# A change to a kernel

A Trainium2 kernel in raw Bass. Each change is traced through the code before it is run; then its result is given, and at the end why.

## The inputs

From the reference program:

~~~python
D_MODEL = 1024
BATCH = 1
SEQ = 256
DEPTH = 1
DEC_BATCH = 8
DEC_SEQ = 8
PAST_LEN = 256
PAGE_SIZE = 128
PLE_DIM = 256
BRANCH_WIDTH = D_MODEL
A_WIDTH = BRANCH_WIDTH
A_GROUPS = 4
A_GROUP_WIDTH = A_WIDTH // A_GROUPS
CHUNK = 128
N_HEADS = 16
HEAD_DIM = BRANCH_WIDTH // N_HEADS
N_KV_HEADS = 4
HEADS_PER_KV = N_HEADS // N_KV_HEADS
CMP_LEN = 32
CMP_STRIDE = 16
CMP_HIDDEN = 256
SEL_LEN = 64
SEL_TOP = 16
SEL_QBLOCK = 64
WINDOW = 512
WIN_QBLOCK = 128
N_BUCKETS = 32
MAX_DISTANCE = 128
N_GROUPS = 4
EXPERTS_PER_GROUP = 8
N_EXPERTS = N_GROUPS * EXPERTS_PER_GROUP
TOP_K = 2
D_EXPERT = 512
MOE_BLOCK = 128
N_KV_SLOTS = 6
N_CACHE_SLOTS = 4
KV_COLS = N_KV_SLOTS * N_KV_HEADS * HEAD_DIM
NSA_GATE_COLS = 3 * N_HEADS
MERGE_GATE_COLS = 2 * D_MODEL
SPLIT_POINTS = (A_WIDTH, 2 * A_WIDTH, 2 * A_WIDTH + BRANCH_WIDTH,
                2 * A_WIDTH + BRANCH_WIDTH + KV_COLS,
                2 * A_WIDTH + BRANCH_WIDTH + KV_COLS + NSA_GATE_COLS)
EPS = 1e-6
NEG = -1e30
~~~

The reference program's inputs, by name, type and shape:

~~~text
x_prompt: float32 [1, 256, 1024]
x_sample: float32 [8, 8, 1024]
cache_kv: float32 [1, 21, 128, 4, 4, 64]
state_win_kv: float32 [1, 8, 256, 2, 4, 64]
page_table: int32 [8, 2]
p_prompt: float32 [1, 1, 256, 256]
p_sample: float32 [1, 8, 8, 256]
rel_bias: float32 [32, 16]
norm_mix: float32 [1, 1024]
w_in: float32 [1, 1024, 6704]
v_norm: float32 [1, 1024]
w_spatial: float32 [1, 4, 128, 128]
b_spatial: float32 [1, 4, 128]
pe_cmp: float32 [1, 2, 32, 64]
w_phi1: float32 [1, 2, 2048, 256]
w_phi2: float32 [1, 2, 256, 64]
w_branch: float32 [1, 2, 1024, 1024]
w_out: float32 [1, 1024, 1024]
norm_ffn: float32 [1, 1024]
w_router_group: float32 [1, 1024, 4]
b_router_group: float32 [1, 4]
w_router_expert: float32 [1, 1024, 32]
b_router_expert: float32 [1, 32]
w_exp_gate: float32 [1, 32, 1024, 512]
w_exp_up: float32 [1, 32, 1024, 512]
w_exp_down: float32 [1, 32, 512, 1024]
norm_ple: float32 [1, 1024]
w_ple_gate: float32 [1, 1024, 1024]
w_ple_proj: float32 [1, 256, 1024]
final_norm: float32 [1024]
~~~

## The kernel

This version passes the check below. Parts that the changes do not touch are left out, as marked.

~~~python
from contextlib import ExitStack
import numpy as np
import concourse.bass as bass
from concourse import mybir
F32 = mybir.dt.float32
I32 = mybir.dt.int32
U32 = mybir.dt.uint32
ALU = mybir.AluOpType
ACT = mybir.ActivationFunctionType
AX = mybir.AxisListType
D = 1024
KT = D // 128
NP, NS, NB = 256, 64, 8
NQ = NS // NB
N = NP + NS
PAST = 256
H, G, HPG, DH = 16, 4, 4, 64
NC = 15
NSEQ = 1 + NB
XROWS = G * NSEQ + 1
BUCKETS, MAX_DISTANCE = 32, 128
MAXD = PAST + NQ - 1
TABN = MAXD + 1 + 127
NE, EPG, NG, DE = 32, 8, 4, 512
SLOTS = 64
EXTRA = N // SLOTS - 1
MORE = N - SLOTS
EPS = 1e-6
NEG = -1e30
TILES = ((0, 128), (128, 128), (256, 64))
EXPERT_SLOTS = ((5, 6, 0), (1, 2, 7), (3, 4, 8))
STORED = NE - 3
COPIES = 16
CU, CV_, CQ, CKV, CGN, CGM = 0, 1024, 2048, 3072, 4608, 4656
K_ID, K_UP, K_BLK, K_REP, K_IOTA, K_E, K_VALID, K_ROW, K_HALF = 0, 128, 256, 320, 384, 704, 736, 737, 743
K_ALL = 744
NOWHERE = 8192.0
# ... lines 38 to 75 left out
    before, jobs = jobs, []
# ... lines 77 to 96 left out
    between = [(("v", c, t), 1 + (t == 2)) for c in range(2) for t in range(3)][1:] + [(("gm", m), 1) for m in range(2 * KT)]
# ... lines 98 to 110 left out
    def assign(some, banks):
        for n, (name, releases) in enumerate(some):
            bank = banks[n % len(banks)]
            full[bank] += 1
            plan[name] = (bank, full[bank], read[bank], read[bank] + releases)
            read[bank] += releases
# ... lines 117 to 125 left out
def ring_plan():
    e = [(("kv", 0), 0, ("kv", 0, 2)), (("kv", 1), 1, ("kv", 1, 2)), (("kv", 2), 2, ("kv", 2, 2)),
         (("w1", 0), 3, ("h1", 0, 1, 0)), (("w1", 1), 0, ("h1", 1, 1, 0)),
         (("q", 0), 1, ("q", 3)), (("q", 1), 2, ("q", 7)),
         (("v", 0), 3, ("v", 0, 2)), (("v", 1), 0, ("v", 1, 2)),
         (("gm", 0), 1, ("gm", 3)), (("gm", 1), 2, ("gm", 7)), (("gm", 2), 3, ("gm", 11)), (("gm", 3), 0, ("gm", 15)),
         (("u", 0), 1, ("u", 3)), (("u", 1), 2, ("u", 7)),
         (("br", 0, 0), 3, ("br", 0, 3)), (("br", 0, 1), 0, ("br", 0, 7)),
         (("br", 1, 0), 1, ("br", 1, 3)), (("br", 1, 1), 2, ("br", 1, 7)),
         (("xo", 0), 3, ("xo", 0, 1)), (("xo", 1), 4, ("xo", 1, 1))]
    return e
def build(nc, x_prompt, x_sample, cache_kv, state_win_kv, page_table, p_prompt, p_sample, rel_bias,
# ... lines 138 to 145 left out
    def at(ap, offset, pattern):
        return bass.AP(tensor=ap.tensor, offset=offset, ap=pattern)
    with ExitStack() as ctx:
        def sb(name, shape, dt=F32):
            return ctx.enter_context(nc.sbuf_tensor(name, shape, dt))
        def sem(name):
            return ctx.enter_context(nc.semaphore(name))
        def scratch(name, shape, dt=F32):
            return nc.dram_tensor(name, shape, dt, kind="Internal").ap()
        ps = ctx.enter_context(nc.psum_tensor("ps", [128, 8, 512], F32))
# ... lines 156 to 189 left out
        slots = [ring[:, s, :] for s in range(4)] + [late[:, s, :] for s in range(2)]
# ... lines 191 to 205 left out
        xe = [reg_x[:, 5120 + 512 * i:5632 + 512 * i].rearrange("p (k n) -> p k n", k=KT) for i in range(2)]
# ... lines 207 to 270 left out
        chunk_in = [sem(f"chunk_in{i}") for i in range(9)]
# ... lines 272 to 295 left out
        sel_ready, gathered, xe_ready, up_done, silu_done, sg_ready, turned, he_ready, down_done, ye_ready, ye_out = (
# ... lines 297 to 299 left out
            [sem(f"ye_out{i}") for i in range(2)])
        ov = {n: sem("more_" + n) for n in ("chunks", "sel", "gathered", "xg", "xg_turned", "xe", "up", "silu", "sg", "turned", "he",
                                            "down", "ye", "added_rows", "stored", "out", "rows", "added")}
        rows_back = [sem(f"rows_back{i}") for i in range(3)]
        gain_f_in, x2_done, y_done = sem("gain_f_in"), sem("x2_done"), sem("y_done")
        act_chain, dve_chain, page_in = sem("act_chain"), sem("dve_chain"), sem("page_in")
        gain_e_in = sem("gain_e_in")
        half_done, early_in, x1_back = sem("half_done"), sem("early_in"), sem("x1_back")
        blank, blanked, row_put, row_in = sem("blank"), sem("blanked"), sem("row_put"), sem("row_in")
        engines = ExitStack()
        block = engines.enter_context(nc.Block())
        def filled(eng, job):
            bank, full, _, _ = plan[job]
            eng.wait_ge(bank_full[bank], full)
            return ps[:, bank, :]
        def release(ins, job):
            ins.then_inc(bank_read[plan[job][0]], 1)
        def evacuated(eng, job):
            bank, _, _, read = plan[job]
            eng.wait_ge(bank_read[bank], read)
        def pieces(name):
            return 4 if name[0:2] == ("br", 1) else 1
        def chunk_count(chunk):
            seen = [0] * 9
            for name, slot, _ in ring_entries:
                seen[slot] += 16 * pieces(name)
                if name == chunk:
                    return slot, seen[slot]
            raise KeyError(chunk)
        def chunk(eng, name):
            slot, count = chunk_count(name)
            eng.wait_ge(chunk_in[slot], count)
            return slots[slot]
        uses = [sum(pieces(name) * (slot == s) for name, slot, _ in ring_entries) for s in range(9)]
        hist = cache_kv[0].rearrange("a (t l) s g d -> a t l (s g) d", l=2)
        @block.sync
        def _(sp):
# ... lines 337 to 344 left out
                sources[("q", c)] = win[:, :, CQ + 512 * c:CQ + 512 * c + 512]
                sources[("v", c)] = win[:, :, CV_ + 512 * c:CV_ + 512 * c + 512]
                sources[("u", c)] = win[:, :, CU + 512 * c:CU + 512 * c + 512]
                sources[("w1", c)] = w_phi1[0, c].rearrange("(j p) n -> p j n", p=128)
                sources[("xo", c)] = w_out[0].rearrange("(k p) n -> p k n", p=128)[:, :, 512 * c:512 * c + 512]
                sources[("br", 0, c)] = w_branch[0, 0].rearrange("(k p) n -> p k n", p=128)[:, :, 512 * c:512 * c + 512]
            for c in range(4):
                sources[("gm", c)] = win[:, :, CGM + 512 * c:CGM + 512 * c + 512]
            def load_history(b):
                for half in range(2):
                    page = sp.value_load(page_sb[0:1, 2 * b + half:2 * b + half + 1], min_val=0, max_val=n_pages - 1)
                    src = hist[bass.ds(page, 1)].rearrange("a t l s d -> (a t) l s d")
                    sp.dma_start(cst_in[b][64 * half:64 * half + 64].rearrange("p l a d -> p l (a d)"),
                                 src[:, :, 0:8, :].rearrange("t l a d -> t l (a d)")).then_inc(hist_in[b], 16)
            exp_src = (w_exp_gate, w_exp_up, w_exp_down)
            def load_weights(e, j, slot):
                src = exp_src[j][0, bass.ds(e, 1)].rearrange("a (p m) n -> p (a m n)", p=128)
                sp.dma_start(slots[slot], src).then_inc(chunk_in[slot], 16)
            def load_matrix(e, j):
                slot = EXPERT_SLOTS[e][j]
                filled(sp, {0: ("br", 0, 7), 1: ("br", 1, 3), 2: ("br", 1, 7), 3: ("xo", 0, 1), 4: ("xo", 1, 1), 5: ("mx", 7),
                            6: ("mx", 7), 7: ("br", 1, 7), 8: ("router", 1)}[slot])
                if slot == 6:
                    evacuated(sp, ("mx", 7))
                    sp.wait_ge(v_out, 16)
                load_weights(e, j, slot)
            before = {}
            for name, slot, job in ring_entries:
                if name == ("xo", 0):
                    load_matrix(0, 0)
                    load_matrix(0, 1)
                if name == ("kv", 1):
                    sp.dma_start(cst[:, K_UP:K_ALL], consts[:, K_UP:K_ALL]).then_inc(cst_sem, 16)
                    sp.dma_start(hot_sb, hot).then_inc(table_in, 16)
                    sp.dma_start(rel_sb[0:BUCKETS, :], rel_bias).then_inc(table_in, 16)
                    sp.dma_start(wgn[:, :, :], w_in[0].rearrange("(k p) n -> p k n", p=128)[:, :, CGN:CGN + 48]).then_inc(small_w, 16)
                if name == ("w1", 1):
                    sp.wait_ge(page_in, 16)
                    for b in range(NB):
                        load_history(b)
                    sp.dma_start(w2[:, :, :, :], w_phi2[0].rearrange("k (h p) d -> p k h d", p=128)).then_inc(w2_in, 16)
                if name == ("v", 0):
                    sp.dma_start(wr[:, :, 0:4], w_router_group[0].rearrange("(k p) n -> p k n", p=128)).then_inc(br_in, 16)
                    sp.dma_start(wr[:, :, 8:40], w_router_expert[0].rearrange("(k p) n -> p k n", p=128)).then_inc(br_in, 16)
                    sp.dma_start(biasr[:, 0:4], at(b_router_group, 0, [[0, 128], [1, 4]])).then_inc(br_in, 16)
                    sp.dma_start(biasr[:, 8:40], at(b_router_expert, 0, [[0, 128], [1, 32]])).then_inc(br_in, 16)
                if slot in before:
                    filled(sp, before[slot])
                elif slot == 4:
                    filled(sp, ("br", 0, 7))
                before[slot] = job
                if name[0:2] == ("br", 1):
                    rows_r = w_branch[0, 1].rearrange("(a r h d) n -> r d a h n", a=2, r=2, h=4)
                    for a in range(2):
                        for r in range(2):
                            sp.dma_start(slots[slot][64 * r:64 * r + 64, 2048 * a:2048 * a + 2048].rearrange("p (h n) -> p h n", h=4),
                                         rows_r[r, :, a, :, 512 * name[2]:512 * name[2] + 512]).then_inc(chunk_in[slot], 16)
                    continue
                src = sources[name]
                k, n = src.shape[1], src.shape[2]
                sp.dma_start(slots[slot][:, 0:k * n].rearrange("p (k n) -> p k n", k=k), src).then_inc(chunk_in[slot], 16)
            load_matrix(0, 2)
            load_matrix(1, 0)
            load_matrix(1, 1)
            filled(sp, ("br", 1, 7))
            for k in range(2):
                sp.dma_start(w_proj[k], w_ple_proj[0, 128 * k:128 * k + 128, :]).then_inc(pp_in, 16)
            load_matrix(2, 0)
            load_matrix(2, 1)
            load_matrix(2, 2)
            sp.wait_ge(blanked, 96)
            sp.wait_ge(xn_dve, 3)
            sp.wait_ge(xn_act, 1)
            down_1 = w_exp_down[0, 1].rearrange("(p m) n -> p (m n)", p=128)
            sp.dma_start(x[:, :, :].rearrange("p t n -> p (t n)"), down_1[:, 0:3072]).then_inc(early_in, 16)
            sp.dma_start(spare[3], down_1[:, 3072:4096]).then_inc(early_in, 16)
            for t in range(2):
                for c in range(2):
                    evacuated(sp, ("pp", c, t))
                sp.dma_start(pp_rows[128 * t:128 * t + 128, :], pp_rows_sb[t]).then_inc(pp_out, 16)
            evacuated(sp, ("pp", 2))
            sp.dma_start(pp_rows[NP:N, :].rearrange("r (c n) -> c r n", c=2), pp_rows_sb[2]).then_inc(pp_out, 16)
            def load_next(e, p):
                sp.wait_ge(up_done, e - 2)
                load_weights(e, 0, EXPERT_SLOTS[p][0])
                load_weights(e, 1, EXPERT_SLOTS[p][1])
            def load_down(e, p):
                sp.wait_ge(down_done, e - 2)
                load_weights(e, 2, EXPERT_SLOTS[p][2])
            for part, (done, sems) in enumerate(((half_done, [early_in] * 2), (up_done, [chunk_in[slot] for slot in EXPERT_SLOTS[0][0:2]]))):
                sp.wait_ge(done, 1)
                for j in range(2):
                    src = exp_src[j][0, 3].rearrange("(p m) n -> p (m n)", p=128)
                    cols_ = slice(2048 * part, 2048 * part + 2048)
                    sp.dma_start(slots[EXPERT_SLOTS[0][j]][:, cols_], src[:, cols_]).then_inc(sems[j], 16)
            sp.wait_ge(pp_out, 48)
            with sp.Fori(1, 10) as i:
                for p in range(3):
                    load_next(i * 3 + p + 1, (p + 1) % 3)
                    load_down(i * 3 + p, p)
            load_next(31, 1)
            load_down(30, 0)
            load_down(31, 1)
            for c in range(2):
                if c == 0:
                    sp.wait_ge(up_done, NE - 1)
                else:
                    sp.wait_ge(down_done, NE - 1)
                src = w_ple_gate[0].rearrange("(k p) n -> p k n", p=128)[:, :, 512 * c:512 * c + 512]
                sp.dma_start(w_pg[c], src).then_inc(pg_in[c], 16)
            for t, (t0, rows) in enumerate(TILES):
                sp.dma_start(pp[0:rows, t, :], pp_rows[t0:t0 + rows, :]).then_inc(pp_in, 16)
            sp.wait_ge(ranked, 1)
            most = sp.value_load(route[:, :].bitcast(I32)[0:1, 1019:1020], min_val=0, max_val=N)
            with sp.If(most > SLOTS):
                sp.wait_ge(down_done, NE)
                with sp.Fori(0, NE) as e:
                    sp.wait_ge(ov["down"], e * EXTRA + 1)
                    for j in range(3):
                        src = exp_src[j][0, bass.ds(e, 1)].rearrange("a (p m) n -> p (a m n)", p=128)
                        sp.dma_start(slots[(1, 2, 7)[j]], src).then_inc(ov["chunks"], 16)
                sp.wait_ge(ov["down"], NE * EXTRA + 1)
        @block.tensor
        def _(pe):
            def begin(job):
                bank, _, read, _ = plan[job]
                if read:
                    pe.wait_ge(bank_read[bank], read)
                return ps[:, bank, :]
            def finish(ins, job):
                ins.then_inc(bank_full[plan[job][0]], 1)
            def x_part(k, t):
                t0, rows = TILES[t]
                out = begin(("hT", k)) if t == 0 else ps[:, plan[("hT", k)][0], :]
                return pe.transpose(out[:, t0:t0 + rows], x[0:rows, t, 128 * k:128 * k + 128], ident[0:rows, 0:rows])
            def by_channel(job, w, m, moving, moving_job=None):
                out = begin(job)
                for k in range(KT):
                    if moving_job:
                        evacuated(pe, (moving_job, k))
                    last = pe.matmul(out[:, 0:N], w[:, k, 128 * m:128 * m + 128], moving[:, k, :],
                                     start=(k == 0), stop=(k == KT - 1))
                finish(last, job)
            def turned_tile(t):
                t0, rows = TILES[t]
                for half in range(2):
                    pe.wait_ge(x2_done, 2 * t + half + 1)
                    out = begin(("hT3", t, half))
                    for k in range(4):
                        c0 = 512 * half + 128 * k
                        last = pe.transpose(out[:, rows * k:rows * k + rows], x[0:rows, t, c0:c0 + 128], ident[0:rows, 0:rows])
                    finish(last, ("hT3", t, half))
            def projected(c, t):
                out = begin(("pp", c, t))
                for k in range(2):
                    last = pe.matmul(out, pT[:, k, 128 * t:128 * t + 128], w_proj[k][:, 512 * c:512 * c + 512],
                                     start=(k == 0), stop=(k == 1))
                finish(last, ("pp", c, t))
            def projected_sample():
                out = begin(("pp", 2))
                for k in range(2):
                    for c in range(2):
                        last = pe.matmul(out[64 * c:64 * c + 64, :], pT[:, k, NP:N], w_proj[k][:, 512 * c:512 * c + 512],
                                         start=(k == 0), stop=(k == 1))
                finish(last, ("pp", 2))
            def gated(c, t):
                for half in range(2):
                    evacuated(pe, ("hT3", t, half))
                pe.wait_ge(pg_in[c], 16)
                by_token(("pg", c, t), hT, w_pg[c], t)
            def combine(i, buf):
# ... lines 516 to 526 left out
                return last
            def by_token(job, stationary, w, t, n_k=KT, cols_=slice(0, 512)):
                t0, rows = TILES[t]
                out = begin(job)
                for k in range(n_k):
                    if rows == 64 and n_k == KT:
                        last = two_halves(out, stationary[:, k, t0:t0 + rows], w[:, k, cols_], k)
                    else:
                        last = pe.matmul(out[0:rows, 0:512], stationary[:, k, t0:t0 + rows], w[:, k, cols_],
                                         start=(k == 0), stop=(k == n_k - 1))
                finish(last, job)
            def two_halves(out, lhs, rhs, k):
                for half in range(2):
                    last = pe.matmul(out[64 * half:64 * half + 64, 0:256], lhs, rhs[:, 256 * half:256 * half + 256],
                                     start=(k == 0), stop=(k == KT - 1))
                return last
            def chunk_k(name, k=8):
                return chunk(pe, name)[:, 0:4096].rearrange("p (k n) -> p k n", k=k)
# ... lines 545 to 725 left out
            def unit(i):
                j, qt = i // 2, i % 2
                return j, j // 4, j % 4, qt, 128 * (qt + 1)
            def gm_parts(first, count):
                for n in range(first, first + count):
                    c, m, k = n // 32, n // 8, n % 8
                    if n % 32 == 0:
                        chunk(pe, ("gm", c))
                    if k == 0:
                        begin(("gm", m))
                    c0 = 512 * k + 128 * (m % 4)
                    ins = pe.matmul(ps[:, plan[("gm", m)][0], 0:N], slots[chunk_count(("gm", c))[0]][:, c0:c0 + 128],
                                    hT[:, k, :], start=(k == 0), stop=(k == 7))
                    if k == 7:
                        finish(ins, ("gm", m))
            def u_parts(first, count):
                for n in range(first, first + count):
                    m, k = n // 8, n % 8
                    if n == 0:
                        chunk(pe, ("u", 0))
                    if k == 0:
                        begin(("u", m))
                    c0 = 512 * k + 128 * m
                    ins = pe.matmul(ps[:, plan[("u", m)][0], 0:N], slots[chunk_count(("u", 0))[0]][:, c0:c0 + 128],
                                    hT[:, k, :], start=(k == 0), stop=(k == 7))
                    if k == 7:
                        finish(ins, ("u", m))
# ... lines 753 to 796 left out
            def turn_sample(c):
                evacuated(pe, ("os", c))
                out = begin(("ot", c))
                finish(pe.transpose(out[0:DH, 0:128], o_rows[c % 2], ident), ("ot", c))
# ... lines 801 to 916 left out
            def turned_half(t, half):
                t0, rows = TILES[t]
                pe.wait_ge(x1_done, 2 * (0, 2, 1)[t] + half + 1)
                out = begin(("hT2", t, half))
                for k in range(4):
                    c0 = 512 * half + 128 * k
                    last = pe.transpose(out[:, rows * k:rows * k + rows], x[0:rows, t, c0:c0 + 128], ident[0:rows, 0:rows])
                finish(last, ("hT2", t, half))
            def routed(t, half):
                t0, rows = TILES[t]
                evacuated(pe, ("hT2", t, half))
                if half == 0:
                    begin(("router", t))
                out = ps[:, plan[("router", t)][0], :]
                for k in range(4 * half, 4 * half + 4):
                    last = pe.matmul(out[0:rows, 0:40], hT[:, k, t0:t0 + rows], wr[:, k, :],
                                     start=(k == 0), stop=(k == KT - 1))
                if half == 1:
                    finish(last, ("router", t))
# ... lines 936 to 974 left out
            def gather(bufs, out, s_ready, count, s_done):
                pe.wait_ge(s_ready, count)
                for t in range(2):
                    for c in range(2):
                        pe.matmul(out[64 * c:64 * c + 64, :], bufs[:, t, :], xn2[:, t, 512 * c:512 * c + 512],
                                  start=(t == 0), stop=False)
                for c in range(2):
                    c0 = 512 * c
                    pe.matmul(out[64 * c:64 * c + 64, 0:256], bufs[0:64, 2, :], xn2[0:64, 2, c0:c0 + 256], start=False, stop=True)
                    last = pe.matmul(ps[64 * c:64 * c + 64, 6, 256:512], bufs[64:128, 2, :], xn2[64:128, 2, c0 + 256:c0 + 512],
                                     start=True, stop=True)
                last.then_inc(s_done, 1)
            def turn_rows(s_ready, count, s_done, bank=7):
                pe.wait_ge(s_ready, count)
                for m in range(4):
                    last = pe.transpose(ps[:, bank, 128 * m:128 * m + 128], xg[:, 128 * m:128 * m + 128], ident)
                last.then_inc(s_done, 1)
            def turn_sel(i, bank):
                pe.wait_ge(selw_ready, i + 1)
                for t, (t0, rows) in enumerate(TILES):
                    last = pe.transpose(ps[:, bank, t0:t0 + rows], selw[0:rows, t, :], ident[0:rows, 0:rows])
                last.then_inc(sel_turned, 1)
            def gate_up(w_gate, w_up, xb, out, halfway=None):
                ws_ = [w.rearrange("p (k n) -> p k n", k=8) for w in (w_gate, w_up)]
                for k in range(KT):
                    for part in range(2):
                        last = pe.matmul(out[64 * part:64 * part + 64, :], xb[:, k, :], ws_[part][:, k, :],
                                         start=(k == 0), stop=(k == KT - 1))
                    if halfway is not None and k == 3:
                        last.then_inc(halfway, 1)
                return last
            def turn(out):
                for m in range(4):
                    last = pe.matmul(out[:, SLOTS * m:SLOTS * m + SLOTS], sg[:, 128 * m:128 * m + 128],
                                     ident[64:128, 64:128], start=True, stop=True)
                return last
            def turn_once(out):
                for m in range(4):
                    last = pe.transpose(out[:, SLOTS * m:SLOTS * m + SLOTS], sg[:, 128 * m:128 * m + 128], ident[64:128, 64:128])
                return last
            def rows_of(slot):
                return [slots[slot][:, 1024 * m:1024 * m + 1024] for m in range(4)]
            def down(w, hb, out, rows=(0, 1, 2, 3), sg_count=None):
                for m in rows:
                    for c in range(2):
                        if (m, c) == (3, 1) and sg_count is not None:
                            pe.wait_ge(sg_ready, sg_count)
                        last = pe.matmul(out[64 * c:64 * c + 64, :], hb[:, m, :], w[m][:, 512 * c:512 * c + 512],
                                         start=(m == 0), stop=(m == 3))
                return last
            projected(0, 1)
            for bank in (0, 6, 7):
                pe.wait_ge(bank_read[bank], plan["expert loop"][bank])
            pe.wait_ge(xn_dve, 3)
            pe.wait_ge(xn_act, 1)
            gather(sel[0], ps[:, 0, :], sel_ready, 1, gathered)
            projected(1, 1)
            pe.wait_ge(xg_added, 1)
            turn_rows(xg_ready, 1, xg_turned)
            projected_sample()
            for bank in range(1, 6):
                pe.wait_ge(bank_read[bank], plan["expert loop"][bank])
            def expert(i, p, keep=None):
                e, par, turn_no = i * 6 + p, p % 2, i * 2 + p // 3 + 1
                w_gate, w_up = EXPERT_SLOTS[p % 3][0:2]
                first, last_one = keep == -1, keep == 3
                if keep is not None and keep >= 2:
                    pe.wait_ge(selT_ready, keep - 1)
                pe.wait_ge(xe_ready, e + 1)
                for slot in (w_gate, w_up):
                    pe.wait_ge(chunk_in[slot], (turn_no + uses[slot]) * 16)
                if first:
                    gate_up(slots[w_gate], slots[w_up], xe[par], ps[:, 2 + par, :], half_done).then_inc(up_done, 1)
                else:
                    if keep == -2:
                        pe.wait_ge(early_in, 64)
                    gate_up(slots[w_gate], slots[w_up], xe[par], ps[:, 2 + par, :]).then_inc(up_done, 1)
                if not first:
                    w_down = before_spare_down() if keep == -3 else before_down(i, p)
                if not last_one:
                    gather(sel[1 - par], ps[:, 1 - par, :], sel_ready, e + 2, gathered)
                if not first:
                    down(w_down, he[1 - par], ps[:, 5 - par, :], (0, 1))
                if not last_one:
                    pe.wait_ge(xg_added, e + 2)
                    turn_rows(xg_ready, e + 2, xg_turned)
                if first:
                    pe.wait_ge(sg_ready, 1)
                else:
                    down(w_down, he[1 - par], ps[:, 5 - par, :], (2, 3), e + 1).then_inc(down_done, 1)
                turn_once(ps[:, 6, :]).then_inc(turned, 1)
                if keep in (0, 1, 2):
                    turn_sel(keep, 2 + par)
            def before_down(i, p):
                e, turn_no = i * 6 + p - 1, i * 2 + (p - 1) // 3 + 1
                pe.wait_ge(he_ready, e + 1)
                pe.wait_ge(ye_ready, e + 1)
                slot = EXPERT_SLOTS[(p - 1) % 3][2]
                if (p - 1) % 3 == 1:
                    turn_no = turn_no - 1
                pe.wait_ge(chunk_in[slot], (turn_no + uses[slot]) * 16)
                return rows_of(slot)
            def before_spare_down():
                pe.wait_ge(he_ready, 2)
                pe.wait_ge(ye_ready, 2)
                pe.wait_ge(early_in, 64)
                return spare
            pe.wait_ge(ranked, 1)
            most = pe.value_load(route[:, :].bitcast(I32)[0:1, 1019:1020], min_val=0, max_val=N)
            for p in range(6):
                expert(0, p, {0: -1, 2: -3, 3: -2}.get(p))
            with pe.Fori(1, 4) as i:
                for p in range(6):
                    expert(i, p)
            for e in range(24, NE):
                expert(e // 6, e % 6, e - STORED + 1 if e >= STORED - 1 else None)
            pe.wait_ge(selT_ready, 3)
            combine(0, ye[1]).then_inc(combined, 1)
            down(before_down(NE // 6, NE % 6), he[1], ps[:, 5, :]).then_inc(down_done, 1)
            pe.wait_ge(ye_ready, NE + 1)
            combine(1, ye[0]).then_inc(combined, 1)
            def last_stage():
                pe.wait_ge(ye_ready, NE + 2)
                combine(2, ye[1])
                turned_tile(0)
                gated(0, 0)
                turned_tile(1)
                turned_tile(2)
                gated(1, 0)
                gated(0, 1)
                gated(1, 1)
                gated(0, 2)
                gated(1, 2)
            with pe.If(most <= SLOTS):
                last_stage()
            with pe.Else():
                pe.sem_inc(ov["down"], 1)
                pe.wait_ge(ye_ready, NE + 2)
                with pe.Fori(0, NE) as e:
                    for blk in range(EXTRA):
# ... lines 1115 to 1119 left out
                        if blk == 0:
                            pe.wait_ge(ov["chunks"], (e + 1) * 48)
                        pe.wait_ge(ov["xe"], n)
                        gate_up(slots[1], slots[2], xe[0], ps[:, 4, :]).then_inc(ov["up"], 1)
                        pe.wait_ge(ov["sg"], n)
                        turn(ps[:, 6, :]).then_inc(ov["turned"], 1)
# ... lines 1126 to 1130 left out
        def _(act):
            chain = [0]
            def link(ins):
                chain[0] += 1
                ins.then_inc(act_chain, 1)
                act.wait_ge(act_chain, chain[0])
            act.dma_start(cst[:, 0:K_UP], consts[:, 0:K_UP]).then_inc(ident_in, 16)
            for n, src in enumerate((norm_mix, norm_ffn, norm_ple)):
                act.dma_start(rows56[8 * n:8 * n + 8, :], src.rearrange("a (k p) -> (a k) p", p=128)).then_inc(rows_in, 16)
            act.dma_start(rows56[24:56, :], pe_cmp[0].rearrange("k (j l) d -> (k j) (l d)", l=2)).then_inc(rows_in, 16)
            def squares(n, src, junk, tile_ready=None):
                act.wait_ge(stat_init, 1)
                for t, (_, rows) in enumerate(TILES):
                    if tile_ready:
                        tile_ready(t)
                    act.activation(junk[0:rows, t, :], src[t][0:rows, :], ACT.Square,
                                   accum_out=stat[0:rows, n, 0, t:t + 1]).then_inc(sq_done, 1)
                act.wait_ge(var_ready, n + 1)
                act.activation(stat[:, n, 2, :], stat[:, n, 1, :], ACT.Sqrt).then_inc(rms_ready, 1)
            def load_sqrt(n):
                act.wait_ge(stat_init, 1)
                link(act.activation(stat[:, n, 2, :], stat[:, 4 if n == 0 else n, 0, :], ACT.Sqrt))
# ... lines 1153 to 1203 left out
            def copy_v(n):
                c, t = n // 3, n % 3
                rows = TILES[t][1]
                src = filled(act, ("v", c, t))
                if t == 2:
                    for half in range(2):
                        c0 = 512 * c + 256 * half
                        release(act.activation(v[t][0:64, c0:c0 + 256], src[64 * half:64 * half + 64, 0:256], ACT.Copy), ("v", c, t))
                else:
                    release(act.activation(v[t][0:rows, 512 * c:512 * c + 512], src[0:rows, :], ACT.Copy), ("v", c, t))
# ... lines 1214 to 1222 left out
            def copy_gm(m):
                src = filled(act, ("gm", m))
                release(act.activation(gmT[m // KT][:, m % KT, :], src[:, 0:N], ACT.Copy), ("gm", m))
# ... lines 1226 to 1285 left out
            def square_row_sums(t):
                rows = TILES[t][1]
                act.wait_ge(x1_done, 2 * (0, 2, 1)[t] + 2)
                act.activation(xn2[0:rows, t, :], x[0:rows, t, :], ACT.Square,
                               accum_out=stat[0:rows, 2, 0, t:t + 1]).then_inc(sq_done, 1)
            def copy_turned(t, half):
                t0, rows = TILES[t]
                src = filled(act, ("hT2", t, half))
                release(act.activation(hT[:, 4 * half:4 * half + 4, t0:t0 + rows],
                                       src[:, 0:4 * rows].rearrange("p (k n) -> p k n", k=4), ACT.Copy), ("hT2", t, half))
            def root(group, ts):
                act.wait_ge(var_ready, 3 + group)
                act.activation(stat[:, 2, 2, ts], stat[:, 2, 1, ts], ACT.Sqrt).then_inc(rms_ready, 1)
# ... lines 1299 to 1316 left out
            def copy_projected(c, t):
                src = filled(act, ("pp", c, t))
                release(act.activation(pp_rows_sb[t][:, 512 * c:512 * c + 512], src, ACT.Copy), ("pp", c, t))
# ... lines 1320 to 1328 left out
            def activated(i, par, last_one=False):
                e = i * 2 + par
                act.wait_ge(up_done, e + 1)
                act.activation(sg.rearrange("p (m q) -> p q m", m=4), ps[0:64, 2 + par, :].rearrange("p (q m) -> p q m", m=4), ACT.Silu).then_inc(silu_done, 1)
                if not last_one:
                    act.wait_ge(gathered, e + 2)
                    act.activation(xg, ps[:, 1 - par, :], ACT.Copy).then_inc(xg_ready, 1)
            def result(i, par, first=False):
                act.wait_ge(down_done, i * 2 + par + 1)
                if not first:
                    act.wait_ge(ye_out[par], i * 16)
                act.activation(ye[par], ps[:, 4 + par, :], ACT.Copy).then_inc(ye_ready, 1)
# ... lines 1341 to 1400 left out
            load_sqrt(3)
            act.wait_ge(up_done, NE)
            def square_x2(t):
                rows = TILES[t][1]
                act.wait_ge(x2_done, 2 * t + 2)
                act.activation(xn2[0:rows, t, :], x[0:rows, t, :], ACT.Square,
                               accum_out=stat[0:rows, 3, 0, t:t + 1]).then_inc(sq_done, 1)
            def copy_x2(t):
                t0, rows = TILES[t]
                src = filled(act, ("hT3", t, 1))
                for k in range(4):
                    ins = act.activation(hT[:, 4 + k, t0:t0 + rows], src[:, rows * k:rows * k + rows], ACT.Copy, scale=cols[:, 20 + k:21 + k])
                release(ins, ("hT3", t, 1))
# ... lines 1414 to 1443 left out
        def _(dve):
            chain = [0]
            def link(ins):
                chain[0] += 1
                ins.then_inc(dve_chain, 1)
                dve.wait_ge(dve_chain, chain[0])
            def rstd(n, squared=None, count=None, ts=slice(0, 3)):
                dve.wait_ge(sq_done, squared or 3 * (n + 1))
                dve.tensor_scalar(stat[:, n, 1, ts], stat[:, n, 0, ts], 1.0 / D, EPS, ALU.mult, ALU.add).then_inc(var_ready, 1)
                dve.wait_ge(rms_ready, count or n + 1)
                dve.reciprocal(stat[:, n, 3, ts], stat[:, n, 2, ts]).then_inc(rstd_ready, 1)
                dve.wait_ge(rstd_ready, count or n + 1)
# ... lines 1456 to 1581 left out
            def maxima(buf, n, view):
                o = 8 * buf
                link(dve.tensor_reduce(small[:, o + 4:o + 6], view, AX.X, ALU.max))
                dve.tensor_scalar(small[:, o:o + 2], small[:, o + 4:o + 6], -1.0, None, ALU.mult).then_inc(neg_max, 1)
            def weighted(n, buf, view, gate, width):
                o = 8 * buf
                dve.wait_ge(exp_done, n + 1)
                link(dve.reciprocal(small[:, o + 6:o + 8], small[:, o + 2:o + 4]))
                link(dve.tensor_tensor(small[:, o + 6:o + 8], small[:, o + 6:o + 8], gate, ALU.mult))
                dve.tensor_tensor(view, view, small[:, o + 6:o + 8].unsqueeze(2).broadcast_to([128, 2, width]),
                                  ALU.mult).then_inc(p_ready, 1)
# ... lines 1593 to 1621 left out
            def place_sample(c):
                src = filled(dve, ("ot", c))[0:64, 0:128].rearrange("p (a r h t) -> p a r h t", a=2, r=2, h=4)
                for par in range(2):
                    release(dve.tensor_copy(obT[64 * par:64 * par + 64, :, NP + NQ * c:NP + NQ * c + NQ].rearrange("p (a h) t -> p a h t", a=2),
                                            src[:, :, par]), ("ot", c))
# ... lines 1627 to 1716 left out
            def copy_turned(t, half):
                t0, rows = TILES[t]
                src = filled(dve, ("hT2", t, half))
                release(dve.tensor_copy(hT[:, 4 * half:4 * half + 4, t0:t0 + rows],
                                        src[:, 0:4 * rows].rearrange("p (k n) -> p k n", k=4)), ("hT2", t, half))
            def r3(a, n):
                return route[:, a:a + 3 * n].rearrange("p (t n) -> p t n", t=3)
# ... lines 1724 to 1736 left out
            def bc(ap, n):
                return ap.unsqueeze(2).broadcast_to([128, 3, n])
# ... lines 1739 to 1795 left out
            rstd(2, 9, 4, slice(1, 2))
            choose((1,), slice(1, 2)).then_inc(assigned, 1)
            src = filled(dve, "rank")
            link(dve.tensor_tensor(rank_a.rearrange("p e t -> p t e"), aa, src[:, 0:96].rearrange("p (t e) -> p t e", t=3), ALU.mult))
            link(dve.tensor_copy(rank_a[64:128, :, 2], rank_a[0:64, :, 2]))
            def select(e, buf, first):
                return dve.tensor_tensor(buf, iota[:, first:first + SLOTS].unsqueeze(1).broadcast_to([128, 3, SLOTS]),
                                         rank_a[:, bass.ds(e, 1), :].rearrange("p a t -> p (a t)").unsqueeze(2).broadcast_to([128, 3, SLOTS]),
                                         ALU.is_equal)
            def times_gain(out, bank=7):
                return dve.tensor_tensor(out.rearrange("p (c m) n -> p m c n", c=2),
                                         ps[:, bank, :].rearrange("p (m c n) -> p m c n", m=4, c=2),
                                         gain_e[:, :].rearrange("p (c m) -> p m c", c=2).unsqueeze(3).broadcast_to([128, 4, 2, SLOTS]),
                                         ALU.mult)
            def add_rows():
                return dve.tensor_tensor(xg[:, 256:512], xg[:, 256:512], ps[:, 6, 256:512], ALU.add)
# ... lines 1812 to 1820 left out
            dve.wait_ge(xg_turned, 1)
            times_gain(xe[0]).then_inc(xe_ready, 1)
            for k, (e_, a_) in enumerate(((e1, a1), (e2, a2))):
                link(dve.tensor_tensor(tmp, a_, ranks, ALU.mult))
# ... lines 1825 to 1848 left out
            def slot_rows():
                dve.wait_ge(row_in, 32)
                dve.tensor_scalar(slot_row[:, :].bitcast(U32), slot_row[:, :], cst[:, K_HALF:K_HALF + 1], None, ALU.add).then_inc(ranked, 1)
            def weigh_slots(n):
                e = STORED + n
                link(dve.tensor_tensor(we1, w1_, a1[:, :, e], ALU.mult))
                link(dve.tensor_tensor(we, w2_, a2[:, :, e], ALU.mult))
                link(dve.tensor_tensor(we, we, we1, ALU.add))
                for t in range(3):
                    ins = dve.tensor_scalar(selw[:, t, :].rearrange("p (a n) -> p a n", a=2),
                                            iota[:, 0:SLOTS].unsqueeze(1).broadcast_to([128, 2, SLOTS]),
                                            rank_a[:, e, t:t + 1], we[:, t:t + 1], ALU.is_equal, ALU.mult)
                ins.then_inc(selw_ready, 1)
            def expert_steps(i, par, last_one=False, keep=None, first=False):
                e = i * 2 + par
                if keep is not None:
# ... lines 1865 to 1868 left out
                dve.wait_ge(silu_done, e + 1)
                dve.wait_ge(up_done, e + 1)
                dve.tensor_tensor(sg.rearrange("p (m q) -> p m q", m=4), sg.rearrange("p (m q) -> p m q", m=4),
                                  ps[64:128, 2 + par, :].rearrange("p (q m) -> p m q", m=4), ALU.mult).then_inc(sg_ready, 1)
                if not last_one:
                    dve.wait_ge(xg_ready, e + 2)
                    add_rows().then_inc(xg_added, 1)
                    dve.wait_ge(xg_turned, e + 2)
                    times_gain(xe[1 - par]).then_inc(xe_ready, 1)
                dve.wait_ge(turned, e + 1)
                if first:
# ... lines 1880 to 1883 left out
                if keep is not None:
                    dve.wait_ge(sel_turned, keep + 1)
                    dve.tensor_copy(selT[keep], ps[:, 2 + par, 0:N]).then_inc(selT_ready, 1)
            expert_steps(0, 0, first=True)
            expert_steps(0, 1)
# ... lines 1889 to 1895 left out
            def main_rows(t):
                rows = TILES[t][1]
                dve.wait_ge(x1_back, (1, 2, 4)[t])
                dve.wait_ge(rows_back[t], 32)
                for k in range(2):
                    dve.scalar_tensor_tensor(out=x[0:rows, t, :], in0=gath[k][t][0:rows, :], scalar=w_main[0:rows, 3 * k + t:3 * k + t + 1],
                                             in1=x[0:rows, t, :], op0=ALU.mult, op1=ALU.add).then_inc(x_main, 1)
                    dve.wait_ge(x_main, 2 * t + k + 1)
            def add_sums(t):
                for c in range(2):
                    xs = x[:, t, 512 * c:512 * c + 512]
                    src = filled(dve, ("cb", t, c))
                    release(dve.tensor_tensor(xs, xs, src, ALU.add), ("cb", t, c))
                    evacuated(dve, ("cb", t, c))
                    dve.sem_inc(x2_done, 1)
            def add_sample_sums():
                xs = x[0:64, 2, 0:512]
                src = filled(dve, ("cb", 2))
                release(dve.tensor_tensor(xs, xs, src[0:64, :], ALU.add), ("cb", 2))
                evacuated(dve, ("cb", 2))
                dve.sem_inc(x2_done, 1)
                dve.wait_ge(cb_shifted, 1)
                xs = x[0:64, 2, 512:1024]
                dve.tensor_tensor(xs, xs, cb_half, ALU.add).then_inc(x2_done, 1)
            def copy_x2(t):
                t0, rows = TILES[t]
                src = filled(dve, ("hT3", t, 0))
                release(dve.tensor_tensor(hT[:, 0:4, t0:t0 + rows], src[:, 0:4 * rows].rearrange("p (k n) -> p k n", k=4),
                                          cols[:, 16:20].unsqueeze(2).broadcast_to([128, 4, rows]), ALU.mult), ("hT3", t, 0))
# ... lines 1925 to 1933 left out
            with dve.Else():
# ... lines 1935 to 1937 left out
                with dve.Fori(0, NE) as e:
                    for blk in range(EXTRA):
# ... lines 1940 to 1943 left out
                        dve.wait_ge(ov["xg_turned"], n)
                        times_gain(xe[0], 5).then_inc(ov["xe"], 1)
                        dve.wait_ge(ov["silu"], n)
                        dve.tensor_tensor(sg.rearrange("p (m q) -> p m q", m=4), sg.rearrange("p (m q) -> p m q", m=4),
# ... lines 1948 to 1968 left out
            for t, (_, rows) in enumerate(TILES):
                for c in range(2):
# ... lines 1971 to 1973 left out
                    link(dve.tensor_tensor(part, part, pp[0:rows, t, 512 * c:512 * c + 512], ALU.mult))
                    dve.tensor_tensor(xs, xs, part, ALU.add).then_inc(y_done, 1)
                dve.wait_ge(sq_done, 13 + t)
                dve.tensor_scalar(stat[:, 4, 1, t:t + 1], stat[:, 4, 0, t:t + 1], 1.0 / D, EPS, ALU.mult, ALU.add).then_inc(var_ready, 1)
# ... lines 1978 to 1982 left out
        def _(pool):
# ... lines 1984 to 1987 left out
            def page_rows(b, half):
                page = pool.value_load(page_sb[0:1, 2 * b + half:2 * b + half + 1], min_val=0, max_val=n_pages - 1)
                return hist[bass.ds(page, 1)].rearrange("a t l s d -> (a t) l s d")
# ... lines 1991 to 2016 left out
            for b in range(NB):
# ... lines 2018 to 2023 left out
                for part, sems in ((0, keys_in), (1, values_in)):
# ... lines 2025 to 2027 left out
                    for half in range(2):
                        pool.dma_start(slc_in[b % 2][64 * half:64 * half + 64, :, cols_].rearrange("p l (a d) -> p l a d", d=DH),
                                       page_rows(b, half)[:, :, 8 + 4 * part:12 + 4 * part, :]).then_inc(sems[b % 2], 16)
                    pool.dma_start(win_in[b % 2][:, :, cols_],
                                   state_win_kv[0, b].rearrange("(t l) s g d -> t l (s g d)", l=2)[:, :, cols_]).then_inc(sems[b % 2], 16)
            wold = state_win_kv.rearrange("a b t s g d -> (a b) t (s g d)")
            pool.dma_start(wnew[:, 0:PAST - NQ, :], wold[:, NQ:PAST, :]).then_inc(out_done, 16)
# ... lines 2035 to 2048 left out
            def halves(rows_dram):
                return rows_dram.rearrange("r (c n) -> c r n", c=2)
            def gather_rows(rows_dram, first_col, sems):
                idx = route[:, :].bitcast(U32)[:, first_col:first_col + 6]
                for t, (_, rows) in enumerate(TILES):
                    for k in range(2):
                        pool.indirect_dma_start(gath[k][t][0:rows, :], None, rows_dram,
                                                bass.IndirectOffsetOnAxis(ap=idx[0:rows, 3 * k + t:3 * k + t + 1], axis=0)
                                                ).then_inc(sems[2 * t + k], 16)
            pool.wait_ge(blanked, 96)
            pool.wait_ge(cst_sem, 16)
# ... lines 2060 to 2077 left out
            pool.wait_ge(ye_out[1], STORED // 2 * 16)
            pool.wait_ge(up_done, NE - 2)
            for t, (t0, rows) in enumerate(TILES):
                for k in range(2):
# ... lines 2082 to 2084 left out
            with pool.If(most > SLOTS):
# ... lines 2086 to 2096 left out
                pool.wait_ge(ov["added"], 6)
            pool.wait_ge(up_done, NE)
            pool.dma_start(gain_f, at(final_norm, 0, [[0, 128], [1, D]])).then_inc(gain_f_in, 16)
            for t in range(2):
# ... lines 2101 to 2107 left out
        def outputs_stored(pool):
            pool.wait_ge(out_done, 64)
        outputs_stored(nc.gpsimd)
_INS = ['x_prompt', 'x_sample', 'cache_kv', 'state_win_kv', 'page_table', 'p_prompt', 'p_sample', 'rel_bias',
# ... lines 2112 to 2114 left out
_OUTS = [('y_prompt', (1, NP, D)), ('y_sample', (NB, NQ, D)), ('kv_rows_prompt', (1, 1, NP, 4, G, DH)),
         ('kv_rows_sample', (1, NB, NQ, 4, G, DH)), ('win_prompt', (1, 1, NP, 2, G, DH)),
         ('win_sample', (1, NB, PAST, 2, G, DH)), ('chunk_v_sample', (1, NB, NQ, D))]
def kernel(**inputs):
# ... lines 2119 to 2123 left out
    for name, a in [(n, inputs[n]) for n in _INS] + [("consts", consts), ("hot", hot), ("other", other)]:
        a = np.ascontiguousarray(a)
        arrays[f"in_{name}_dram"] = a
        args.append(nc.dram_tensor(f"in_{name}_dram", a.shape, mybir.dt.from_np(a.dtype), kind="ExternalInput").ap())
    for name, shape in _OUTS:
        args.append(nc.dram_tensor(f"out_{name}_dram", shape, F32, kind="ExternalOutput").ap())
# ... lines 2130 to 2133 left out
~~~

## The check

Each version is built for the chip and then run in the instruction-level simulator with its race detector on. The run must end, and the outputs must be finite and agree with the reference within bounds. A version can fail by a data race, a semaphore race, a deadlock, NaN or inf, wrong values, a read of memory that it has not written, or a refusal by the build. The simulator fills memory that was never written with NaN and refuses most reads of bytes that still belong to an earlier tile.

## Change 1, to the kernel above

~~~diff
--- before.py
+++ after.py
@@ -360,6 +360,10 @@
             def load_weights(e, j, slot):
                 src = exp_src[j][0, bass.ds(e, 1)].rearrange("a (p m) n -> p (a m n)", p=128)
                 sp.dma_start(slots[slot], src).then_inc(chunk_in[slot], 16)
+            def load_half(e, j, p, part):
+                cols_ = slice(2048 * part, 2048 * part + 2048)
+                src = exp_src[j][0, bass.ds(e, 1)].rearrange("a (p m) n -> p (a m n)", p=128)
+                sp.dma_start(slots[EXPERT_SLOTS[p][j]][:, cols_], src[:, cols_]).then_inc(chunk_in[EXPERT_SLOTS[p][part]], 16)
             def load_matrix(e, j):
                 slot = EXPERT_SLOTS[e][j]
                 filled(sp, {0: ("br", 0, 7), 1: ("br", 1, 3), 2: ("br", 1, 7), 3: ("xo", 0, 1), 4: ("xo", 1, 1), 5: ("mx", 7),
@@ -367,7 +371,11 @@
                 if slot == 6:
                     evacuated(sp, ("mx", 7))
                     sp.wait_ge(v_out, 16)
-                load_weights(e, j, slot)
+                if j < 2:
+                    load_half(e, j, e, 0)
+                    load_half(e, j, e, 1)
+                else:
+                    load_weights(e, j, slot)
             before = {}
             for name, slot, job in ring_entries:
                 if name == ("xo", 0):
@@ -425,18 +433,14 @@
             evacuated(sp, ("pp", 2))
             sp.dma_start(pp_rows[NP:N, :].rearrange("r (c n) -> c r n", c=2), pp_rows_sb[2]).then_inc(pp_out, 16)
             def load_next(e, p):
-                sp.wait_ge(up_done, e - 2)
-                load_weights(e, 0, EXPERT_SLOTS[p][0])
-                load_weights(e, 1, EXPERT_SLOTS[p][1])
+                for part, done in enumerate((half_done, up_done)):
+                    sp.wait_ge(done, e - 2)
+                    for j in range(2):
+                        load_half(e, j, p, part)
             def load_down(e, p):
                 sp.wait_ge(down_done, e - 2)
                 load_weights(e, 2, EXPERT_SLOTS[p][2])
-            for part, (done, sems) in enumerate(((half_done, [early_in] * 2), (up_done, [chunk_in[slot] for slot in EXPERT_SLOTS[0][0:2]]))):
-                sp.wait_ge(done, 1)
-                for j in range(2):
-                    src = exp_src[j][0, 3].rearrange("(p m) n -> p (m n)", p=128)
-                    cols_ = slice(2048 * part, 2048 * part + 2048)
-                    sp.dma_start(slots[EXPERT_SLOTS[0][j]][:, cols_], src[:, cols_]).then_inc(sems[j], 16)
+            load_next(3, 0)
             sp.wait_ge(pp_out, 48)
             with sp.Fori(1, 10) as i:
                 for p in range(3):
@@ -994,14 +998,15 @@
                 for t, (t0, rows) in enumerate(TILES):
                     last = pe.transpose(ps[:, bank, t0:t0 + rows], selw[0:rows, t, :], ident[0:rows, 0:rows])
                 last.then_inc(sel_turned, 1)
-            def gate_up(w_gate, w_up, xb, out, halfway=None):
+            def gate_up(w_gate, w_up, xb, out, between=None):
                 ws_ = [w.rearrange("p (k n) -> p k n", k=8) for w in (w_gate, w_up)]
                 for k in range(KT):
                     for part in range(2):
                         last = pe.matmul(out[64 * part:64 * part + 64, :], xb[:, k, :], ws_[part][:, k, :],
                                          start=(k == 0), stop=(k == KT - 1))
-                    if halfway is not None and k == 3:
-                        last.then_inc(halfway, 1)
+                    if between is not None and k == 3:
+                        last.then_inc(half_done, 1)
+                        pe.wait_ge(*between)
                 return last
             def turn(out):
                 for m in range(4):
@@ -1041,14 +1046,9 @@
                 if keep is not None and keep >= 2:
                     pe.wait_ge(selT_ready, keep - 1)
                 pe.wait_ge(xe_ready, e + 1)
-                for slot in (w_gate, w_up):
-                    pe.wait_ge(chunk_in[slot], (turn_no + uses[slot]) * 16)
-                if first:
-                    gate_up(slots[w_gate], slots[w_up], xe[par], ps[:, 2 + par, :], half_done).then_inc(up_done, 1)
-                else:
-                    if keep == -2:
-                        pe.wait_ge(early_in, 64)
-                    gate_up(slots[w_gate], slots[w_up], xe[par], ps[:, 2 + par, :]).then_inc(up_done, 1)
+                pe.wait_ge(chunk_in[w_gate], turn_no * 32 + uses[w_gate] * 16)
+                second = (chunk_in[w_up], turn_no * 32 + uses[w_up] * 16)
+                gate_up(slots[w_gate], slots[w_up], xe[par], ps[:, 2 + par, :], second).then_inc(up_done, 1)
                 if not first:
                     w_down = before_spare_down() if keep == -3 else before_down(i, p)
                 if not last_one:
@@ -1077,12 +1077,12 @@
             def before_spare_down():
                 pe.wait_ge(he_ready, 2)
                 pe.wait_ge(ye_ready, 2)
-                pe.wait_ge(early_in, 64)
+                pe.wait_ge(early_in, 32)
                 return spare
             pe.wait_ge(ranked, 1)
             most = pe.value_load(route[:, :].bitcast(I32)[0:1, 1019:1020], min_val=0, max_val=N)
             for p in range(6):
-                expert(0, p, {0: -1, 2: -3, 3: -2}.get(p))
+                expert(0, p, {0: -1, 2: -3}.get(p))
             with pe.Fori(1, 4) as i:
                 for p in range(6):
                     expert(i, p)
~~~

### Trace

1. Hunks in order.
- H1 adds `load_half(e, j, p, part)`: columns `2048*part` to `+2048` of matrix j go into `slots[EXPERT_SLOTS[p][j]]`, with +16 on `chunk_in[EXPERT_SLOTS[p][part]]`. The semaphore is chosen by part, not by matrix.
- H2: `load_matrix` with j<2 issues part 0, then part 1, of one matrix.
- H3: `load_next` waits `half_done >= e-2` and loads both first halves, then waits `up_done >= e-2` and loads both second halves. The expert-3 block becomes `load_next(3, 0)`.
- H4: after k==3 `gate_up` increments `half_done` and waits on `between`.
- H5: PE waits `chunk_in[w_gate] >= turn_no*32 + uses*16` before, and the same form on `chunk_in[w_up]` midway. The `early_in >= 64` wait for expert 3 goes.
- H6: `before_spare_down` waits `early_in >= 32`; `keep == -2` is dropped.

2. Operands. A slot is viewed `p (k n)` with k=8 over 4096 columns, so k=0..3 read columns 0:2048 (part 0) and k=4..7 read 2048:4096 (part 1). Each DMA moves [128, 2048] fp32 from SP, DRAM to SBUF, no cast, and increments by 16. No new buffer is allocated.

3. `uses`, from `ring_plan`, with 4 pieces for `("br",1,·)`.
- Slot 1: kv1, q0, gm0, u0, br10 gives 1+1+1+1+4 = 8, base 128.
- Slot 2: kv2, q1, gm1, u1, br11 gives 8, base 128.
- Slot 3: w1_0, v0, gm2, br00, xo0 gives 5, base 80.
- Slot 4: xo1 gives base 16. Slots 5 and 6 have base 0.

4. Steady counts. Each expert adds 32 to its gate-slot semaphore (two part-0 DMAs) and 32 to its up-slot semaphore (two part-1 DMAs). `turn_no = i*2 + p//3 + 1`.
- Expert 3 (turn 2): waits `chunk_in[5] >= 64`, `chunk_in[6] >= 64`; experts 0 and 3 give 64 each.
- Expert 16 (i=2, p=4, turn 6): `chunk_in[1] >= 192+128 = 320`; experts 1,4,7,10,13,16 give 6×32 above 128.
- Expert 31 (i=5, p=1, turn 11): 352+128 = 480; experts 1,4,…,31 are eleven.
The totals agree with the waits.

5. Can the next turn's increments meet a wait early? Expert e+3's part 0 needs `half_done >= e+1`, raised by expert e's k=3 matmul, which follows PE's gate-semaphore wait. Its part 1 needs `up_done >= e+1`, which follows the midway wait. So each wait sees exactly two DMAs of its own turn and is met only at their full count. The Trainium skill, DMA: Bandwidth & Descriptors, warns that a partial count over two DMAs in flight on one semaphore proves nothing; the full count is what is used here.

6. Write after read. `load_next(4,1)` (first loop trip, p=0) waits `half_done >= 2`: expert 1 has read columns 0:2048 of slots 1 and 2. The increment sits on the last matmul of k=3. The Trainium skill, TensorE: Matmul & The Clock Gate, states that matmuls finish in program order, so it covers the eight before. At k==3 `last` is the (k=3, part 1) matmul; the `up_done` increment lands on the k=7 matmul, a different instruction. The overflow call passes no `between`, so `half_done` ends at 32 and the largest wait is 29.

7. Deadlock? SP order is N4, D3, N5, D4, … Expert e midway needs part 1 of N(e), which needs `up_done >= e-2`, raised by expert e-3. SP reaches N(e) after D(e-2), which waits `down_done >= e-4`; that is the down of expert e-5, issued inside expert e-4. All lie earlier on PE. `load_next(3,0)` needs only expert 0's counts, and expert 0's loads are issued before it. No cycle.

8. `early_in`. The two increments of the removed block go; the two `down_1` DMAs remain, total 32, and the wait is 32. Any other waiter on `early_in` or `half_done` in left-out lines cannot be seen.

9. Prologue, where one matrix's two halves go to two semaphores. Does an expert increment land on a ring semaphore before PE has waited for the ring chunk?
- Expert 0: `load_matrix(0,0)` gives 5 and 6 each +16; `load_matrix(0,1)` the same. Slots 5 and 6 hold no ring entry. The waits at 32 need all four DMAs by halves. Slot 6's writes keep `evacuated(sp, ("mx",7))` and `v_out`.
- Expert 1: `load_matrix(1,0)` waits `filled(("br",1,3))`, writes slot 1, and its part 1 increments `chunk_in[2]`. The ring chunk `("br",1,1)` lives in slot 2, and PE waits for it at `chunk_in[2] >= 128` (64 plus four pieces). The job br(1,3) belongs to chunk `("br",1,0)` in slot 1, so it does not by itself show that PE has passed the slot-2 wait.

10. What did SP wait before that? `load_matrix(0,2)` waits only `("br",0,7)`. In the ring loop, `("xo",0)` first runs `load_matrix(0,0)`, which waits `filled(("mx",7))`. The slot table frees slots 5 and 6 on mx 7, and adds slot 1 on br(1,3), slot 2 on br(1,7). Where mx 7 lies against the br(1,·) jobs on PE is in left-out lines. The printed order loads the br(1,1) pieces before that wait, and `w_out` chunks after it. If mx 7 precedes PE's wait on chunk br(1,1), the extra +16 on `chunk_in[2]` is ordered after br(1,3) but not against the wait at 128: three pieces plus the expert half reach 128.

11. Expert 2: `load_matrix(2,0)` waits `filled(("xo",0,1))`, writes slot 3, and its part 1 increments `chunk_in[4]`. Chunk `("xo",1)` is waited at `chunk_in[4] >= 16`. SP's earlier waits are br(1,7) and xo(0,1); the wait on `("xo",1,1)` comes only in `load_matrix(2,1)`, afterwards. Job xo(0,1) is the last reader of slot 3. Unless PE waits for chunk xo1 before it finishes xo(0,1), the value 16 can come from either the xo1 DMA or the expert half, or from a mix. The DMA page states that completion is not FIFO per issuing engine, so issue order does not settle it. The PE lines for xo are left out; the printed lines contain nothing that orders this increment after the wait.

12. Before the change each expert load incremented only its own slot's semaphore after `filled` on that slot's last job, which closed both cases. The change breaks that pairing for slots 2 and 4.

13. Weighing. Steady counts, reuse waits, `early_in` and progress all close. Two prologue increments are left unordered by the printed lines: expert 1's gate part 1 on `chunk_in[2]` against the wait at 128 for `("br",1,1)`, met first, and expert 2's gate part 1 on `chunk_in[4]` against the wait at 16 for `("xo",1)`. By the printed lines, either is a wait that different increments can meet. A stale read of slot 2 or 4 would only follow from it. Both would close only if PE takes the second chunk's wait before finishing the first chunk's last job, which no printed line shows. The forecast is a semaphore race.

Verdict before the run: it fails with a semaphore race (chance of passing: 27 in 100).

### Result

The version failed with a semaphore race.

~~~text
SemaphoreRace: SP (I-345) increments semaphore 118:chunk_in2 from 128 to 144 and is not ordered after PE (I-2607)'s wait for it >= 128, which can be met by SP (I-325) (incremented it to 80), SP (I-326) (incremented it to 96), SP (I-327) (incremented it to 112), SP (I-328) (incremented it to 128) and also by SP (I-326) (incremented it to 96), SP (I-327) (incremented it to 112), SP (I-328) (incremented it to 128) and this update: on hardware the wait may pass after either.
~~~

## Trying a fix

Steps 9 and 10 found it: I-345 is the gate's part 1 of expert 1, raising `chunk_in[2]` from 128 to 144 against the wait at 128. That increment must follow the up slot's `filled`; moving it there also covers step 11's `chunk_in[4]` case.

~~~diff
--- before.py
+++ after.py
@@ -372,7 +372,10 @@
                     evacuated(sp, ("mx", 7))
                     sp.wait_ge(v_out, 16)
-                if j < 2:
-                    load_half(e, j, e, 0)
-                    load_half(e, j, e, 1)
+                if j == 0:
+                    load_half(e, 0, e, 0)
+                elif j == 1:
+                    load_half(e, 1, e, 0)
+                    load_half(e, 0, e, 1)
+                    load_half(e, 1, e, 1)
                 else:
                     load_weights(e, j, slot)
~~~

The gate's part 1 now follows `filled` on br(1,7) for slot 2 and xo(1,1) for slot 4, and PE finishes those jobs only after waiting for their chunks. Each expert still adds 32 to both semaphores, so the totals stand. No wait is added or moved, and the waits that the gate's part 1 now follows need no expert load, so no cycle arises. The remaining risk is a left-out user of `half_done` or `early_in`, or a fault that the early stop hid. Chance of passing: 88 in 100.

The patched version passed the check.

The run confirms that the patch cures the race on `chunk_in[2]`; the patched version was not run on a chip. No run showed a race on `chunk_in[4]`. That PE waits for the chunks before finishing those jobs was a guess at left-out lines. "must follow the up slot's `filled`" is too strong: any SP wait on something after PE's wait would do, and so would an SP wait for the increments that PE's wait counted. The first three experts' gate part 1 is issued later than in the failed version, after the waits for the up slot.

## Why change 1 failed

The message reports an increment that is not ordered after a wait for at least a count. The rule is that an increment which such a wait does not count is safe if it is ordered after that wait, or after the increments that the wait counted. This one is ordered after neither. Before the change `load_matrix` raised the semaphore of a slot with ring entries only after `filled` on that slot's own last ring job, and for `chunk_in[2]` that is `("br", 1, 7)`. The change let the gate's part 1 raise it after slot 1's `filled`, on `("br", 1, 3)`.

A chip is exposed: the Trainium skill, DMA: Bandwidth & Descriptors, states that a later DMA's early engine completions can fill a shared count, so PE could read stale slot 2 bytes (not run).

The trace in hindsight. Steps 9 and 10 decided it. Step 12's "incremented only its own slot's semaphore" is false: expert 3's first halves and `down_1` incremented `early_in`; it holds for `load_matrix`. Step 13's "close only if PE takes the second chunk's wait before finishing the first chunk's last job" is false for slot 2: `("mx", 7)` finishing after that wait would also close it, as step 10 says. Step 6's "the eight before" is miscounted: k=0..3 is eight matmuls in all, so seven precede the one that carries the increment. Steps 8, 10 and 11 rested on left-out lines. The result settles step 10: no SP wait orders the increment. Step 11's `chunk_in[4]` race stays unconfirmed, since the patched version orders that increment too.

To carry over. When a change makes a DMA signal a semaphore other than that of the slot it fills, check for each earlier wait on that semaphore that the new increment is ordered after the wait, or after the increments that the wait counted, above all where the prologue hands ring slots over to a new use.
